# A change to a kernel

A Trainium2 kernel in raw Bass. Each change is traced through the code before it is run; then its result is given, and at the end why.

## The inputs

From the reference program:

~~~python
D_MODEL = 1024
BATCH = 1
SEQ = 512
DEPTH = 2
MLA_HEADS = 8
Q_LORA = 384
KV_LORA = 256
QK_NOPE = 64
QK_ROPE = 32
QK_HEAD = QK_NOPE + QK_ROPE
V_HEAD = 64
MLA_WIDTH = MLA_HEADS * V_HEAD
ROPE_BASE = 10000.0
Q_BLOCK = 128
POOL_WINDOWS = (2, 4, 8, 16)
POOL_GROUPS = len(POOL_WINDOWS)
POOL_WIDTH = 512
POOL_GC = POOL_WIDTH // POOL_GROUPS
N_BRANCHES = 2
IN_SPLITS = (Q_LORA, KV_LORA, QK_ROPE, POOL_WIDTH, N_BRANCHES * D_MODEL)
IN_WIDTH = sum(IN_SPLITS)
PEER_HEADS = 8
N_KEYS = 128
N_EXPERTS = N_KEYS * N_KEYS
PEER_KEY_DIM = 256
PEER_HALF = PEER_KEY_DIM // 2
PEER_TOPK = 16
PEER_CHUNK = 128
RMS_EPS = 1e-6
kernel_name = "hybrid_mla_pool_peer_encoder"
_drawn_inputs = setup_inputs
def setup_inputs(seed: int = 0) -> dict:
    key = jax.random.key(seed)
    ks = jax.random.split(key, 24)
    f32 = jnp.float32
    def nrm(k, shape, scale):
        return jax.random.normal(k, shape, f32) * scale
    def gain(k, shape):
        return 1.0 + 0.1 * jax.random.normal(k, shape, f32)
    L = DEPTH
    x = jax.random.normal(ks[0], (BATCH, SEQ, D_MODEL), f32)
    offsets = jax.random.randint(ks[1], (BATCH, 1), 0, 4096, dtype=jnp.int32)
    positions = jnp.arange(SEQ, dtype=jnp.int32)[None, :] + offsets
    return {
        "x": x,
        "positions": positions,
        "norm1_g": gain(ks[2], (L, D_MODEL)),
        "w_in": nrm(ks[3], (L, D_MODEL, IN_WIDTH), D_MODEL ** -0.5),
        "q_lora_g": gain(ks[4], (L, Q_LORA)),
        "kv_lora_g": gain(ks[5], (L, KV_LORA)),
        "w_uq": nrm(ks[6], (L, Q_LORA, MLA_HEADS * QK_HEAD), Q_LORA ** -0.5),
        "w_ukv": nrm(ks[7], (L, KV_LORA, MLA_HEADS * (QK_NOPE + V_HEAD)), KV_LORA ** -0.5),
        "q_head_g": gain(ks[8], (L, QK_HEAD)),
        "k_head_g": gain(ks[9], (L, QK_HEAD)),
        "w_o_mla": nrm(ks[10], (L, MLA_WIDTH, D_MODEL), MLA_WIDTH ** -0.5),
        "pool_w": nrm(ks[11], (L, POOL_GROUPS, POOL_GC, POOL_GC), POOL_GC ** -0.5),
        "pool_scale": gain(ks[12], (L, POOL_WIDTH)),
        "w_pool_out": nrm(ks[13], (L, POOL_WIDTH, D_MODEL), POOL_WIDTH ** -0.5),
        "gate_bias": nrm(ks[14], (L, N_BRANCHES, D_MODEL), 0.1),
        "w_out": nrm(ks[15], (L, D_MODEL, D_MODEL), D_MODEL ** -0.5),
        "norm2_g": gain(ks[16], (L, D_MODEL)),
        "peer_wq": nrm(ks[17], (L, D_MODEL, PEER_HEADS * PEER_KEY_DIM), D_MODEL ** -0.5),
        "peer_keys": nrm(ks[18], (L, PEER_HEADS, 2, N_KEYS, PEER_HALF), PEER_HALF ** -0.5),
        "peer_u": nrm(ks[19], (L, N_EXPERTS, D_MODEL), D_MODEL ** -0.5),
        "peer_v": nrm(ks[20], (L, N_EXPERTS, D_MODEL), PEER_HEADS ** -0.5),
    }
def setup_inputs(seed=0):
    import zlib
    import numpy as np
    out = dict(_drawn_inputs(seed))
    spreads = {}
    factors = {}
    for name, (base, spread) in spreads.items():
        noise = np.random.default_rng([zlib.crc32(name.encode()), seed]).standard_normal(out[name].shape)
        drawn = base * np.exp(spread * noise) if base else spread * noise
        out[name] = __import__('jax').numpy.asarray(drawn.astype(out[name].dtype))
    for name, factor in factors.items():
        out[name] = (out[name] * factor).astype(out[name].dtype)
    return out
~~~

## The kernel

This version passes the check below. Parts that the changes do not touch are left out, as marked.

~~~python
from contextlib import ExitStack
import numpy as np
import concourse.bass as bass
from concourse import mybir
ACT = mybir.ActivationFunctionType
ALU = mybir.AluOpType
AX = mybir.AxisListType.X
F32 = mybir.dt.float32
F32R = mybir.dt.float32r
U32 = mybir.dt.uint32
I32 = mybir.dt.int32
P = 128
LAYERS = 2
SEQ = 512
D = 1024
TT = SEQ // P
KD = D // P
HEADS, NOPE, ROPE, VH = 8, 64, 32, 64
QK = NOPE + ROPE
HALF = ROPE // 2
Q_LORA, KV_LORA = 384, 256
QT_, KVT = Q_LORA // P, KV_LORA // P
GROUPS = 4
# ... lines 24 to 28 left out
J_C, J_P, J_KPE, J_UQ, J_UKV, J_POOL, J_WPO = 0, 5, 9, 10, 13, 15, 16
# ... lines 30 to 32 left out
V_N1, V_N2, V_QG, V_KVG, V_PS, V_GB, V_QH, V_KH, V_ALL = 0, 8, 16, 19, 21, 25, 41, 42, 43
TB = 64
NTB = SEQ // TB
PER = dict(
# ... lines 37 to 43 stand in the diff
    mix_high=8, key_scores=16, key_scores_taken=16, best_shifted=1, best_exp=1, choice_ready=1,
    choice_transposed=3, onehots_ready=128, routed=128, routing_taken=128, routing_stored0=64,
    routing_stored1=64, v_loaded0=1024, v_loaded1=1024, v_high=128, v_low=128, gelu_done=128, weighted=128,
    weighted_high=128, weighted_low=128, routing_loaded0=512, routing_loaded1=512, output_product=512,
    residual_added=8 + 512,
    gelu_stored0=256, gelu_stored1=256, gelu_stored2=256, gelu_stored3=256, gelu_loaded0=256, gelu_loaded1=256,
)
STARTS = dict(low_part=2, block_used=4, residual_added=1, weighted=4, v_low=2, head_stored=1, key_scores=2,
              key_scores_taken=2, routing_stored0=1, routing_stored1=1, output_product=9, gelu_done=2,
              routed=2, routing_taken=2, gate_applied=2)
def program(nc, x, pos, inv_freq, ident, edge, vecs, stream, peer_keys, peer_u, peer_v, out):
# ... lines 55 to 57 left out
    with ctx:
        def sb(name, shape, dt=F32):
            return ctx.enter_context(nc.sbuf_tensor(name, shape, dt))
        X = sb("X", [P, TT, D])
        XH = sb("XH", [P, KD, SEQ], F32R)
        XL = sb("XL", [P, KD, SEQ], F32R)
        RAW = sb("RAW", [P, 2, 1024])
        RH = sb("RH", [P, 4, 1024], F32R)
        RL = sb("RL", [P, 4, 1024], F32R)
        IDN = sb("IDN", [P, P])
        IOTA = sb("IOTA", [P, P])
        ONES = sb("ONES", [P, 1])
        EDGE = sb("EDGE", [P, GROUPS, 2, PAD])
        VEC = sb("VEC", [P, V_ALL])
        COS = sb("COS", [P, TT, HALF])
# ... lines 73 to 78 stand in the diff
        start = nc.sbuf_base - size
        def at(name, offset, shape, dt=F32):
            n = 4
            for s in shape[1:]:
                n *= s
            assert offset + n <= size, name
            return nc.alloc_sbuf_tensor_at(name, shape, dt, offset=start + offset)
        K = 1024
        CH = at("CH", 0, [P, 5, SEQ], F32R)
        CL = at("CL", 10 * K, [P, 5, SEQ], F32R)
# ... lines 89 to 92 left out
        XS = at("XS", 20 * K, [P, TT, D])
# ... lines 94 to 100 left out
        GATE = at("GATE", 36 * K, [P, 2, SEQ])
# ... lines 102 to 115 left out
        YH = at("YH", 36 * K, [P, GROUPS, SEQ], F32R)
        YL = at("YL", 44 * K, [P, GROUPS, SEQ], F32R)
        OH = at("OH", 52 * K, [P, GROUPS, SEQ], F32R)
        OL = at("OL", 60 * K, [P, GROUPS, SEQ], F32R)
        SQC = at("SQC", 68 * K, [P, 5, SEQ])
        GAB = at("GAB", 68 * K, [P, 2 * KD, SEQ])
# ... lines 122 to 127 stand in the diff
        CAND = at("CAND", 14 * K, [P, TT, 256])
        CW = at("CW", 18 * K, [P, TT, 256])
        EQ = at("EQ", 22 * K, [P, TT, TOPK, TOPK])
# ... lines 131 to 157 left out
        PS = ctx.enter_context(nc.psum_tensor("PS", [P, 8, 512], F32))
# ... lines 159 to 166 left out
        S = type("Sems", (), sems)
        def count(layer, name, n):
            return layer * PER[name] + n + STARTS.get(name, 0)
        def apart(engine):
            engine.sem_inc(passed, 1)
        block = ctx.enter_context(nc.Block())
        @block.sync
        def _(sp):
# ... lines 175 to 177 left out
            sp.dma_start(IDN[:], ident).then_inc(const_in, 16)
            sp.dma_start(EDGE[:].rearrange("p g e c -> p (g e c)"), edge).then_inc(const_in, 16)
            with sp.Fori(0, LAYERS) as l:
# ... lines 181 to 183 left out
                sp.dma_start(VEC[:], vecs[l]).then_inc(S.vectors_loaded, 16)
                with sp.Fori(0, J_WQ // 4) as i:
                    for k in range(4):
                        sp.wait_ge(S.low_part, count(l, "low_part", 4 * i + k - 1))
                        load_block(stream[l, 4 * i + k], k % 2)
                def load_query(n, q, slot):
                    sp.wait_ge(S.low_part, count(l, "low_part", n - 1))
                    load_block(stream[l, J_WQ + q], slot)
                def load_experts(n, c, slot):
                    sp.wait_ge(S.low_part, count(l, "low_part", n - 1))
# ... lines 194 to 272 left out
        def _(pe):
            pe.wait_ge(iota_made, 1)
            pe.wait_ge(const_in, 80)
            with pe.Fori(0, LAYERS) as l:
                def passes(acc, sh, sl, mh, ml, first, last):
                    pe.matmul(acc, sh, mh, start=first, stop=False)
                    pe.matmul(acc, sh, ml, start=False, stop=False)
                    return pe.matmul(acc, sl, mh, start=False, stop=last)
                def by_columns(bank, slot, ks=range(KD)):
                    for k in ks:
                        w = slice(k * P, (k + 1) * P)
                        m = passes(PS[:, bank, :], RH[:, slot, w], RL[:, slot, w], XH[:, k, :], XL[:, k, :],
                                   k == 0, k == KD - 1)
                    return m
# ... lines 287 to 296 stand in the diff
                for j in range(J_C, J_P):
                    if j >= 2:
                        pe.wait_ge(S.taken_by_dve, count(l, "taken_by_dve", j - 1))
                    pe.wait_ge(S.low_part, count(l, "low_part", j + 1))
                    by_columns(2 * (j % 2), j % 4).then_inc(S.block_used, 1)
                for j in range(J_P, J_KPE):
                    pe.wait_ge(S.taken_by_dve, count(l, "taken_by_dve", min(j - 1, 5)))
                    if j >= 7:
# ... lines 305 to 317 stand in the diff
                    for col, js in ((t, range(QT_)), (4 + t, range(QT_, QT_ + KVT))):
                        for j in js:
# ... lines 320 to 374 stand in the diff
                    for a in range(2):
                        h = 2 * pair + a
                        gate = J_GATE + 4 * pair + 2 * a
                        pe.wait_ge(S.head_sliced, count(l, "head_sliced", h + 1))
                        pe.wait_ge(S.head_stored, count(l, "head_stored", h))
                        for t in range(TT):
                            pe.transpose(PS[0:QK, 0, t * P:(t + 1) * P], QSL[:, t, :], IDN[:])
                        pe.wait_ge(S.taken_by_act, count(l, "taken_by_act", 8 + 2 * h))
                        for t in range(TT):
                            m = pe.transpose(PS[0:QK, 1, t * P:(t + 1) * P], KSL[:, t, :], IDN[:])
                        m.then_inc(S.head_transposed, 1)
                        pe.wait_ge(S.low_part, count(l, "low_part", gate + 1))
                        by_columns(6, 2 * a).then_inc(S.block_used, 1)
                        pe.wait_ge(S.head_high, count(l, "head_high", h + 1))
                        pe.wait_ge(S.head_low, count(l, "head_low", h + 1))
                        for t in range(TT):
                            tok = slice(t * P, (t + 1) * P)
                            passes(PS[:, 2 + t, :], QH[0:QK, tok], QL[0:QK, tok], KH[0:QK, :], KL[0:QK, :],
                                   True, True).then_inc(S.head_scores, 1)
                        pe.wait_ge(S.low_part, count(l, "low_part", gate + 2))
                        by_columns(1, 2 * a + 1, range(0, 4))
                        for t in range(TT):
                            by_columns(1, 2 * a + 1, range(4 + t, 5 + t))
                            pe.wait_ge(S.head_exp, count(l, "head_exp", 4 * h + t + 1))
                            if t == 1:
                                pe.wait_ge(S.taken_by_act, count(l, "taken_by_act", 8 + 2 * h + 1))
                            if t >= 2:
                                pe.wait_ge(S.probs_taken, count(l, "probs_taken", 4 * h + t - 1))
                            for k in range(TT):
                                m = pe.transpose(PS[:, 7 - t % 2, k * P:(k + 1) * P], PR[:, t, k * P:(k + 1) * P], IDN[:])
                            m.then_inc(S.probs_transposed, 1)
                        pe.wait_ge(S.probs_transposed, count(l, "probs_transposed", 4 * h + 4))
                        pe.sem_inc(S.block_used, 1)
                        pe.wait_ge(S.probs_taken, count(l, "probs_taken", 4 * h + 4))
                        for t in range(TT):
                            for k in range(TT):
                                m = pe.matmul(PS[:, 0, t * VH:(t + 1) * VH], PT[:, k, t * P:(t + 1) * P],
                                              KV[:, k, bass.ds(h * P + NOPE, VH)], start=k == 0, stop=k == TT - 1)
                        m.then_inc(S.head_output, 1)
                pe.wait_ge(S.head_stored, count(l, "head_stored", HEADS))
                for w in range(4):
                    for t in range(TT):
                        m = pe.transpose(PS[:, 4 + w, t * P:(t + 1) * P], O[:, t, w * P:(w + 1) * P], IDN[:])
                    m.then_inc(S.attn_transposed, 1)
                pe.wait_ge(S.attn_low, count(l, "attn_low", 4))
                pe.wait_ge(S.taken_by_act, count(l, "taken_by_act", 24))
                for j in range(J_WO, J_WOUT):
# ... lines 422 to 428 stand in the diff
                pe.wait_ge(S.mix_full, count(l, "mix_full", 8))
                pe.wait_ge(mix_low, l * 8 + 8)
                for j in range(J_WOUT, J_WQ):
                    pe.wait_ge(S.low_part, count(l, "low_part", j + 1))
                    h, kk = divmod(j - J_WOUT, 4)
                    for t in range(TT):
                        for i in range(2):
                            k, w, tok = 2 * kk + i, slice(i * 512, (i + 1) * 512), slice(t * P, (t + 1) * P)
                            m = passes(PS[:, 4 * h + t, :], XH[:, k, tok], XL[:, k, tok],
                                       RH[:, j % 4, w], RL[:, j % 4, w], k == 0, k == KD - 1)
                    m.then_inc(S.block_used, 1)
# ... lines 440 to 442 left out
                def fill(f, n, slot, bank, ks=range(KD)):
                    if ks[0] == 0:
                        pe.wait_ge(S.gelu_done, count(l, "gelu_done", f - 1))
                        pe.wait_ge(S.low_part, count(l, "low_part", n + 1))
                    m = by_columns(bank, slot, ks)
                    if ks[-1] == KD - 1:
                        m.then_inc(S.block_used, 1)
                def query(n, k, block, slot, fills):
                    pe.wait_ge(S.low_part, count(l, "low_part", block + 1))
                    by_columns(2 * (k % 2), slot).then_inc(S.block_used, 1)
                    for a in fills[:1]:
                        fill(*a)
                    pe.wait_ge(S.taken_by_act, count(l, "taken_by_act", 24 + n + 1))
# ... lines 456 to 490 left out
                def hidden(it, m):
                    c = FILLED + 4 * it + m
                    pe.wait_ge(S.gelu_done, count(l, "gelu_done", c - 3))
                    pe.wait_ge(S.low_part, count(l, "low_part", J_U + c + 1))
                    by_columns(m, m).then_inc(S.block_used, 1)
                def output(it, pair):
# ... lines 497 to 499 left out
                    for o in range(8):
                        t, h = divmod(o, 2)
                        pe.wait_ge(S.residual_added, count(l, "residual_added", 8 + 8 * g + o - 3))
                        for i in range(2):
                            s, tok, w = 2 * (pair % 2) + i, slice(t * P, (t + 1) * P), slice(h * 512, (h + 1) * 512)
# ... lines 505 to 521 left out
        def _(act):
# ... lines 523 to 526 left out
            with act.Fori(0, LAYERS) as l:
                def hi(i, j):
                    n = 4 * i + j
                    act.wait_ge(sems[f"block_loaded{j % 2}"], 16 * (l * (JOBS // 2) + 2 * i + j // 2 + 1))
                    act.wait_ge(S.block_used, count(l, "block_used", n - 3))
                    act.activation(RH[:, j % 4, :], RAW[:, j % 2, :], ACT.Copy).then_inc(S.high_part, 1)
                def norm(n):
                    for t in range(TT):
                        m = act.activation(XS[:, t, :], X[:, t, :], ACT.Square, accum_out=NRM[:, 0, t:t + 1])
                    m.then_inc(S.squares_summed, 1)
                    act.wait_ge(S.variance_inverted, count(l, "variance_inverted", n + 1))
                    act.activation(NRM[:, 2, :], NRM[:, 1, :], ACT.Sqrt).then_inc(S.rms_ready, 1)
# ... lines 539 to 545 stand in the diff
                norm(0)
                hi(0, 0)
                hi(0, 1)
                split_norm(0, V_N1)
                for j in range(J_C, J_P):
                    hi(0, j + 2)
                    act.wait_ge(S.block_used, count(l, "block_used", j + 1))
                    act.activation(CH[:, j, :], PS[:, 2 * (j % 2), :], ACT.Copy,
                                   scale=VEC[:, V_QG + j:V_QG + j + 1])
                    act.activation(SQC[:, j, :], PS[:, 2 * (j % 2), :], ACT.Square).then_inc(S.latent_squared, 1)
                for j in range(J_P, J_KPE):
                    hi(0, j + 2)
# ... lines 558 to 590 stand in the diff
                with act.Fori(0, HEADS // 2) as pair:
                    for a in range(2):
                        h = 2 * pair + a
                        def gate(m):
# ... lines 595 to 602 stand in the diff
                                       scale=VEC[0:QK, V_KH:V_KH + 1]).then_inc(S.head_high, 1)
                        gate(0)
                        for t in range(TT):
                            act.wait_ge(S.head_max, count(l, "head_max", 4 * h + t + 1))
                            act.activation(PR[:, t, :], PS[:, 2 + t, :], ACT.Exp, bias=NMX[:, t:t + 1],
                                           accum_out=RSM[:, t:t + 1]).then_inc(S.head_exp, 1)
                        gate(1)
                for w in range(4):
                    act.wait_ge(S.attn_transposed, count(l, "attn_transposed", w + 1))
                    act.activation(OH[:, w, :], PS[:, 4 + w, :], ACT.Copy).then_inc(S.attn_high, 1)
                for j in range(J_WO, J_WOUT):
                    hi(0, j + 2)
                    for m in range(2):
                        n = 2 * (j - J_WO) + m
                        act.wait_ge(S.mix_full, count(l, "mix_full", n + 1))
                        act.activation(XH[:, n, :], T2[:, n % 2, :], ACT.Copy).then_inc(S.mix_high, 1)
                for j in range(J_WOUT, J_WQ):
                    hi(0, j + 2)
# ... lines 621 to 623 left out
                def take_query(n, k, block):
                    act.wait_ge(S.block_used, count(l, "block_used", block + 1))
                    act.wait_ge(S.key_scores, count(l, "key_scores", n - 1))
                    act.activation(QF[:, k % 2, :], PS[:, 2 * (k % 2), :], ACT.Copy).then_inc(S.taken_by_act, 1)
                def fill_gelu(f, n, turn, slot):
                    act.wait_ge(S.block_used, count(l, "block_used", n + 1))
# ... lines 630 to 653 left out
                act.activation(GW[:], BV[:], ACT.Exp).then_inc(S.best_exp, 1)
                with act.Fori(0, NTB // 2) as b:
                    for k in range(8):
# ... lines 657 to 660 left out
                        for n in range(4):
                            act.wait_ge(S.routed, count(l, "routed", 32 * b + 4 * k + n + 1))
                            tok = 16 * (k % 4) + 4 * n
                            act.activation(STAGE[s][:, :, tok:tok + 4], PS[:, 4 + n % 2, :].rearrange("p (t i) -> p i t", t=4),
                                           ACT.Copy).then_inc(S.routing_taken, 1)
                        f = 32 + 8 * b + k
                        fill_gelu(f, J_U + f, 8 + 2 * b + k // 4, k % 4)
                def position(it, q, last=False):
# ... lines 669 to 671 left out
                    act.activation(VHI[:, q % 4, :], VRAW[:, q % 2, :], ACT.Copy).then_inc(S.v_high, 1)
                    if new:
                        act.wait_ge(S.block_used, count(l, "block_used", J_U + FILLED + 4 * it + m + 1))
# ... lines 675 to 679 left out
                    act.activation(WHI[:, q % 4, :], WF[:, q % 2, :], ACT.Copy).then_inc(S.weighted_high, 1)
# ... lines 681 to 688 left out
        def _(dve):
# ... lines 690 to 713 left out
            dve.tensor_scalar(TURN, ROTC[:, 1], top, -2 * np.pi, ALU.is_gt, ALU.mult)
            dve.drain()
            dve.tensor_tensor(ROTC[:, 1], ROTC[:, 1], TURN, ALU.add)
# ... lines 717 to 720 left out
            with dve.Fori(0, LAYERS) as l:
                def norm(n):
                    dve.wait_ge(S.squares_summed, count(l, "squares_summed", n + 1))
                    dve.tensor_scalar(NRM[:, 0, :], NRM[:, 0, :], 1.0 / D, EPS, ALU.mult, ALU.add)
                    dve.drain()
                    dve.reciprocal(NRM[:, 1, :], NRM[:, 0, :]).then_inc(S.variance_inverted, 1)
                    dve.wait_ge(S.rms_ready, count(l, "rms_ready", n + 1))
                    for t in range(TT):
                        m = dve.tensor_scalar(XS[:, t, :], X[:, t, :], NRM[:, 2, t:t + 1], None, ALU.mult)
                    m.then_inc(S.rows_normed, 1)
# ... lines 731 to 741 stand in the diff
                    m = dve.memset(PADDED[:, g, PAD + SEQ:], 0.0)
                dve.drain()
                for j in range(J_C, J_P):
# ... lines 745 to 757 stand in the diff
                    bufs = (WA, WB)
                    dve.tensor_tensor(WA[:, 1:528], src[:, 1:528], src[:, 0:527], ALU.add)
                    dve.drain()
                    have = 0
                    lo_i, hi_i = 1, 528
                    for step in range(g):
# ... lines 764 to 766 left out
                        dve.tensor_tensor(b[:, lo_i:hi_i], a[:, lo_i - d:hi_i - d], a[:, lo_i + d:hi_i + d], ALU.add)
# ... lines 768 to 770 left out
                    dve.tensor_tensor(win[:, PAD:2 * PAD], win[:, PAD:2 * PAD], EDGE[:, g, 0, :], ALU.mult)
                    dve.tensor_tensor(win[:, SEQ:SEQ + PAD], win[:, SEQ:SEQ + PAD], EDGE[:, g, 1, :], ALU.mult)
                    dve.drain()
                    other = bufs[1 - have]
                    dve.scalar_tensor_tensor(other[:, 0:SEQ], win[:, PAD:PAD + SEQ], 0.5 ** (g + 1),
                                             src[:, PAD:PAD + SEQ], ALU.mult, ALU.subtract)
# ... lines 777 to 779 left out
                    m = dve.tensor_tensor(MIXL[:, g, :], other[:, 0:SEQ], MIXH[:, g, :].bitcast(F32), ALU.subtract)
                    if g == GROUPS - 1:
                        m.then_inc(S.window_means, 1)
# ... lines 783 to 789 stand in the diff
                sinq = SIN[:].unsqueeze(2).to_broadcast([P, TT, HEADS, HALF])
                def rotate(x1, x2, cos, sin, r):
                    dve.tensor_tensor(r[0], x1, cos, ALU.mult)
                    dve.tensor_tensor(r[1], x2, sin, ALU.mult)
                    dve.tensor_tensor(r[2], x1, sin, ALU.mult)
                    dve.tensor_tensor(r[3], x2, cos, ALU.mult)
                    dve.drain()
                    dve.tensor_tensor(x1, r[0], r[1], ALU.subtract)
                    dve.tensor_tensor(x2, r[2], r[3], ALU.add)
# ... lines 799 to 801 left out
                rotate(KPE[:, :, 0:HALF], KPE[:, :, HALF:ROPE], COS[:], SIN[:],
# ... lines 803 to 805 left out
                dve.tensor_tensor(SQT[:], qv, qv, ALU.mult)
# ... lines 807 to 809 left out
                dve.tensor_tensor(SQT[:, :, 0:NOPE], kn, kn, ALU.mult)
                dve.tensor_tensor(ROT[:, 0, 0:TT * ROPE].rearrange("p (t e) -> p t e", t=TT), KPE[:], KPE[:], ALU.mult)
                dve.drain()
                dve.tensor_reduce(SMALL[:, 160:192], SQT[:, :, 0:NOPE], AX, ALU.add)
                dve.tensor_reduce(KPS, ROT[:, 0, 0:TT * ROPE].rearrange("p (t e) -> p t e", t=TT), AX, ALU.add)
                dve.drain()
                sk = SMALL[:, 160:192].rearrange("p (t h) -> p t h", t=TT)
                dve.tensor_tensor(sk, sk, KPS.unsqueeze(2).to_broadcast([P, TT, HEADS]), ALU.add)
                dve.drain()
                dve.tensor_scalar(SMALL[:, 128:192], SMALL[:, 128:192], 1.0 / QK, EPS, ALU.mult, ALU.add)
                dve.drain()
                dve.reciprocal(SMALL[:, 128:192], SMALL[:, 128:192]).then_inc(S.heads_variance, 1)
                dve.wait_ge(S.heads_rms, count(l, "heads_rms", 1))
                apart(dve)
                def slice_head(h):
                    def head_scale(r, n):
                        return r[:, :, bass.ds(h, 1)].to_broadcast([P, TT, n])
                    dve.tensor_tensor(QSL[:], Q[:, :, bass.ds(h, 1), :].rearrange("p t o e -> p (t o) e"),
                                      head_scale(RQ, QK), ALU.mult)
                    dve.tensor_tensor(KSL[:, :, 0:NOPE], KV[:, :, bass.ds(h * P, NOPE)], head_scale(RK, NOPE), ALU.mult)
                    dve.tensor_tensor(KSL[:, :, NOPE:QK], KPE[:], head_scale(RK, ROPE), ALU.mult).then_inc(S.head_sliced, 1)
                def head(h, last=False):
                    dve.wait_ge(S.head_high, count(l, "head_high", h + 1))
                    dve.scalar_tensor_tensor(QL[0:QK, :], PS[0:QK, 0, :], GQS[0:QK, :], QH[0:QK, :].bitcast(F32),
                                             ALU.mult, ALU.subtract)
                    dve.scalar_tensor_tensor(KL[0:QK, :], PS[0:QK, 1, :], VEC[0:QK, V_KH:V_KH + 1],
                                             KH[0:QK, :].bitcast(F32), ALU.mult, ALU.subtract).then_inc(S.head_low, 1)
                    if not last:
                        slice_head(h + 1)
                    for t in range(TT):
                        dve.wait_ge(S.head_scores, count(l, "head_scores", 4 * h + t + 1))
                        dve.tensor_reduce(NMX[:, t:t + 1], PS[:, 2 + t, :], AX, ALU.max, negate=True).then_inc(S.head_max, 1)
                    for t in range(TT):
                        dve.wait_ge(S.probs_transposed, count(l, "probs_transposed", 4 * h + t + 1))
                        dve.tensor_copy(PT[:, :, t * P:(t + 1) * P],
                                        PS[:, 7 - t % 2, :].rearrange("p (k q) -> p k q", k=TT)).then_inc(S.probs_taken, 1)
                    dve.wait_ge(S.head_exp, count(l, "head_exp", 4 * h + 4))
                    dve.reciprocal(RIN, RSM)
                    dve.drain()
                    dve.wait_ge(S.head_output, count(l, "head_output", h + 1))
                    dve.tensor_tensor(O[:, :, bass.ds(h * VH, VH)],
                                      PS[:, 0, 0:TT * VH].rearrange("p (t e) -> p t e", t=TT),
                                      RIN.unsqueeze(2).to_broadcast([P, TT, VH]), ALU.mult).then_inc(S.head_stored, 1)
                    dve.drain()
                slice_head(0)
                with dve.Fori(0, HEADS // 2 - 1) as pair:
                    head(2 * pair)
                    head(2 * pair + 1)
                head(HEADS - 2)
                head(HEADS - 1, last=True)
                for w in range(4):
                    dve.wait_ge(S.attn_high, count(l, "attn_high", w + 1))
                    dve.tensor_tensor(OL[:, w, :], PS[:, 4 + w, :], OH[:, w, :].bitcast(F32), ALU.subtract).then_inc(S.attn_low, 1)
                dve.wait_ge(S.gate_applied, count(l, "gate_applied", 2 * KD))
                for j in range(J_WO, J_WOUT):
                    dve.wait_ge(S.block_used, count(l, "block_used", j + 1))
                    for m in range(2):
                        n = 2 * (j - J_WO) + m
                        dve.tensor_tensor(T2[:, m, :], PS[:, 2 * (j % 2) + m, :], GAB[:, n, :], ALU.mult)
                        dve.drain()
                        dve.tensor_tensor(T2[:, m, :], T2[:, m, :], GAB[:, KD + n, :], ALU.add).then_inc(S.mix_full, 1)
                        dve.wait_ge(S.mix_high, count(l, "mix_high", n + 1))
                        dve.tensor_tensor(XL[:, n, :], T2[:, m, :], XH[:, n, :].bitcast(F32), ALU.subtract).then_inc(mix_low, 1)
                    dve.drain()
                    dve.engine_nop().then_inc(S.taken_by_dve, 1)
                for j in range(J_WOUT, J_WQ):
                    h, kk = divmod(j - J_WOUT, 4)
                    if kk == 3:
                        dve.wait_ge(S.block_used, count(l, "block_used", j + 1))
                        for t in range(TT):
                            w = slice(h * 512, (h + 1) * 512)
                            dve.tensor_tensor(X[:, t, w], PS[:, 4 * h + t, :], X[:, t, w], ALU.add).then_inc(S.residual_added, 1)
# ... lines 882 to 945 left out
                dve.tensor_tensor(gw, gw, BS[:, 1, :].unsqueeze(2).to_broadcast([P, TT * PH, TOPK]),
                                  ALU.mult).then_inc(S.choice_ready, 1)
# ... lines 948 to 951 left out
                with dve.Fori(0, 64) as i:
                    for s in range(2):
                        dve.wait_ge(S.routed, count(l, "routed", 2 * i + s - 1))
                        for t in range(4):
                            tok = 8 * i + 4 * s + t
# ... lines 957 to 960 left out
                def add_outputs(g, first):
                    for o in range(first, first + 4):
# ... lines 963 to 965 left out
                        dve.tensor_tensor(X[:, t, w], PS[:, 4 + o % 4, :], X[:, t, w], ALU.add).then_inc(S.residual_added, 1)
                def position(it, q, first=False):
# ... lines 968 to 975 left out
                    dve.tensor_tensor(WF[:, q % 2, :].rearrange("p (b t) -> p b t", b=NTB),
                                      gelu.rearrange("p (b t) -> p b t", b=NTB),
                                      GC[:, new, :, q % 2, :], ALU.mult).then_inc(S.weighted, 1)
# ... lines 979 to 996 left out
        def _(pool):
            for name, value in STARTS.items():
                pool.sem_inc(sems[name], value)
            pool.iota(IOTA[:], [[1, P]], base=0, channel_multiplier=0,
                      allow_small_or_imprecise_dtypes=True).then_inc(iota_made, 1)
            with pool.Fori(0, LAYERS) as l:
                def low(i, k):
                    pool.wait_ge(S.high_part, count(l, "high_part", 4 * i + k + 1))
                    pool.tensor_tensor(RL[:, k % 4, :], RAW[:, k % 2, :], RH[:, k % 4, :].bitcast(F32),
                                       ALU.subtract).then_inc(S.low_part, 1)
# ... lines 1007 to 1011 left out
                pool.wait_ge(S.latent_summed, count(l, "latent_summed", 1))
                apart(pool)
                pool.memset(GAB[:, 0:KD, :], 1.0)
                pool.drain()
                with pool.Fori(0, 4) as i:
                    for k in range(4):
                        low(i, J_GATE + k + 2)
# ... lines 1019 to 1025 stand in the diff
                    for k in range(4):
                        low(i, k)
def laid_out(x, positions, norm1_g, w_in, q_lora_g, kv_lora_g, w_uq, w_ukv, q_head_g, k_head_g,
             w_o_mla, pool_w, pool_scale, w_pool_out, gate_bias, w_out, norm2_g,
# ... lines 1030 to 1033 left out
    cols = lambda w, a, b: w[:, :, a:b].reshape(L, KD, P, (b - a) // P, P).transpose(0, 3, 2, 1, 4).reshape(L, -1, P, D)
    p0 = Q_LORA + KV_LORA + ROPE
    stream[:, J_C:J_P] = cols(w_in, 0, Q_LORA + KV_LORA)
    stream[:, J_P:J_KPE] = cols(w_in, p0, p0 + 512)
    stream[:, J_KPE, :, :KD * ROPE] = w_in[:, :, Q_LORA + KV_LORA:p0].reshape(L, KD, P, ROPE).transpose(0, 2, 1, 3).reshape(L, P, -1)
    stream[:, J_POOL, :, :512] = pool_w.transpose(0, 2, 1, 3).reshape(L, P, 512)
# ... lines 1040 to 1042 left out
    stream[:, J_UQ:J_UKV, :, :768] = w_uq.reshape(L, QT_, P, 768)
# ... lines 1044 to 1048 left out
    for at, a in ((V_N1, norm1_g), (V_N2, norm2_g), (V_QG, q_lora_g), (V_KVG, kv_lora_g), (V_PS, pool_scale),
                  (V_GB, gate_bias.reshape(L, -1))):
# ... lines 1051 to 1084 left out
~~~

## The check

Each version is built for the chip and then run in the instruction-level simulator with its race detector on. The run must end, and the outputs must be finite and agree with the reference within bounds. A version can fail by a data race, a semaphore race, a deadlock, NaN or inf, wrong values, a read of memory that it has not written, or a refusal by the build. The simulator fills memory that was never written with NaN and refuses most reads of bytes that still belong to an earlier tile. The race detector takes semaphore waits and drains, with what follows from them, as order. Queue order serves between TensorE's matmuls and transposes, except in the row-tile case below; on another engine it does not order a compute instruction's write after an earlier compute instruction's read, whatever the distance. It also counts as data races, when nothing orders them, two engines on one PSUM bank and 32-partition quadrant, reads included; two matmuls from different row tiles of one tiling mode into one bank and quadrant; and two Pool instructions in which different Q7 cores both read or both write the same 16 partitions, the cores being counted from each operand's start partition. A wait on an engine's compute instruction covers its earlier compute instructions. Most reads of SBUF or PSUM bytes last written under another tensor's name are refused, padding included.

## Change 1, to the kernel above

~~~diff
--- before.py
+++ after.py
@@ -37,7 +37,7 @@
     vectors_loaded=16, keys_loaded=16, block_loaded0=16 * JOBS // 2, block_loaded1=16 * JOBS // 2,
     high_part=JOBS, low_part=JOBS, block_used=JOBS, squares_summed=2, variance_inverted=2, rms_ready=2,
     rows_normed=2, norm_transposed=2 * KD, norm_high=2 * KD, norm_low=2 * KD, taken_by_act=40,
-    taken_by_dve=10, latent_squared=5, latent_summed=1, latent_variance=1, latent_rms=1, window_means=1,
+    taken_by_dve=10, latent_squared=5, latent_summed=1, latent_variance=1, latent_rms=1, kpe_taken=1, kpe_transposed=1, window_means=1,
     pool_high=4, pool_low=4, qkv_product=8, qkv_taken=8, heads_variance=1, heads_rms=1, head_sliced=8,
     head_transposed=8, head_high=8, head_low=8, gate_applied=16, head_scores=32, head_max=32, head_exp=32, probs_transposed=32,
     probs_taken=32, head_output=8, head_stored=8, attn_transposed=4, attn_high=4, attn_low=4, mix_full=8,
@@ -73,6 +73,7 @@
         SIN = sb("SIN", [P, TT, HALF])
         NRM = sb("NRM", [P, 3, TT])
         CN = sb("CN", [P, 3, 8])
+        NGB = sb("NGB", [P, 2 * KD])
         GQS = sb("GQS", [P, 1])
         size = 117 * 1024
         sb("arena", [P, size // 4])
@@ -122,6 +123,7 @@
         Q = at("Q", 100 * K, [P, TT, HEADS, QK])
         T2 = at("T2", 100 * K, [P, 2, SEQ])
         KPE = at("KPE", 112 * K, [P, TT, ROPE])
+        KPT = at("KPT", 114 * K, [P, SEQ])
         KEYS = at("KEYS", 0, [P, 2 * PH * NK])
         QF = at("QF", 8 * K, [P, 2, SEQ])
         SW = at("SW", 12 * K, [P, TT, NK])
@@ -287,10 +289,10 @@
                 def transpose_norm(n):
                     pe.wait_ge(S.rows_normed, count(l, "rows_normed", n + 1))
                     for k in range(KD):
-                        if k >= 2:
-                            pe.wait_ge(S.norm_low, count(l, "norm_low", KD * n + k - 1))
+                        if k >= 4:
+                            pe.wait_ge(S.norm_low, count(l, "norm_low", KD * n + k - 3))
                         for t in range(TT):
-                            m = pe.transpose(PS[:, k % 2, t * P:(t + 1) * P], XS[:, t, k * P:(k + 1) * P], IDN[:])
+                            m = pe.transpose(PS[:, k % 4, t * P:(t + 1) * P], XS[:, t, k * P:(k + 1) * P], IDN[:])
                         m.then_inc(S.norm_transposed, 1)
                     pe.wait_ge(S.norm_low, count(l, "norm_low", KD * (n + 1)))
                 transpose_norm(0)
@@ -305,13 +307,10 @@
                         pe.wait_ge(S.taken_by_act, count(l, "taken_by_act", j - 6))
                     pe.wait_ge(S.low_part, count(l, "low_part", j + 1))
                     by_columns(2 * (j % 2), j % 4).then_inc(S.block_used, 1)
-                pe.wait_ge(S.taken_by_act, count(l, "taken_by_act", 3))
                 pe.wait_ge(S.low_part, count(l, "low_part", J_KPE + 1))
-                for t in range(TT):
-                    for k in range(KD):
-                        s, tok, w = J_KPE % 4, slice(t * P, (t + 1) * P), slice(k * ROPE, (k + 1) * ROPE)
-                        m = passes(PS[:, 2, t * ROPE:(t + 1) * ROPE], XH[:, k, tok], XL[:, k, tok],
-                                   RH[:, s, w], RL[:, s, w], k == 0, k == KD - 1)
+                for k in range(KD):
+                    s, w = J_KPE % 4, slice(k * ROPE, (k + 1) * ROPE)
+                    m = passes(PS[0:ROPE, 4, :], RH[:, s, w], RL[:, s, w], XH[:, k, :], XL[:, k, :], k == 0, k == KD - 1)
                 m.then_inc(S.block_used, 1)
                 pe.wait_ge(S.latent_squared, count(l, "latent_squared", 5))
                 for t in range(TT):
@@ -320,55 +319,63 @@
                             m = pe.matmul(PS[:, 7, col:col + 1], SQC[:, j, t * P:(t + 1) * P], ONES[:],
                                           start=j == js[0], stop=j == js[-1])
                 m.then_inc(S.latent_summed, 1)
+                pe.wait_ge(S.kpe_taken, count(l, "kpe_taken", 1))
+                for t in range(TT):
+                    m = pe.transpose(PS[:, 5, t * ROPE:(t + 1) * ROPE], KPT[0:ROPE, t * P:(t + 1) * P], IDN[0:ROPE, 0:ROPE])
+                m.then_inc(S.kpe_transposed, 1)
                 pe.wait_ge(S.taken_by_act, count(l, "taken_by_act", 4))
-                pe.wait_ge(S.taken_by_dve, count(l, "taken_by_dve", 6))
-                pe.wait_ge(S.low_part, count(l, "low_part", J_UKV))
-                for t in range(TT):
-                    if t >= 2:
-                        pe.wait_ge(S.qkv_taken, count(l, "qkv_taken", t - 1))
-                    tok = slice(t * P, (t + 1) * P)
-                    for h in range(2):
-                        for k in range(QT_):
+                for k in range(QT_):
+                    pe.wait_ge(S.low_part, count(l, "low_part", J_UQ + k + 1))
+                    for t in range(TT):
+                        if k == 0 and t == 2:
+                            pe.wait_ge(S.taken_by_dve, count(l, "taken_by_dve", 6))
+                        if k == 0 and t == 3:
+                            pe.wait_ge(S.latent_variance, count(l, "latent_variance", 1))
+                        tok, s = slice(t * P, (t + 1) * P), (J_UQ + k) % 4
+                        for h in range(2):
                             w = slice(h * 384, (h + 1) * 384)
-                            m = passes(PS[:, 2 * (t % 2) + h, 0:384], CH[:, k, tok], CL[:, k, tok],
-                                       RH[:, (J_UQ + k) % 4, w], RL[:, (J_UQ + k) % 4, w], k == 0, k == QT_ - 1)
-                    m.then_inc(S.qkv_product, 1)
+                            m = passes(PS[:, 2 * t + h, 0:384], CH[:, k, tok], CL[:, k, tok],
+                                       RH[:, s, w], RL[:, s, w], k == 0, k == QT_ - 1)
+                        if k == QT_ - 1:
+                            m.then_inc(S.qkv_product, 1)
+                    if k < QT_ - 1:
+                        m.then_inc(S.block_used, 1)
                 pe.wait_ge(S.qkv_product, count(l, "qkv_product", 4))
-                pe.sem_inc(S.block_used, QT_)
+                pe.sem_inc(S.block_used, 1)
                 pe.wait_ge(S.low_part, count(l, "low_part", J_UKV + 2))
                 for t in range(TT):
-                    pe.wait_ge(S.qkv_taken, count(l, "qkv_taken", t + 3))
+                    pe.wait_ge(S.qkv_taken, count(l, "qkv_taken", t + 1))
                     tok = slice(t * P, (t + 1) * P)
                     for h in range(2):
                         for k in range(KVT):
                             w = slice(h * 512, (h + 1) * 512)
-                            m = passes(PS[:, 2 * (t % 2) + h, :], CH[:, QT_ + k, tok], CL[:, QT_ + k, tok],
+                            m = passes(PS[:, 2 * t + h, :], CH[:, QT_ + k, tok], CL[:, QT_ + k, tok],
                                        RH[:, (J_UKV + k) % 4, w], RL[:, (J_UKV + k) % 4, w], k == 0, k == KVT - 1)
                     m.then_inc(S.qkv_product, 1)
                 pe.wait_ge(S.qkv_product, count(l, "qkv_product", 8))
                 pe.sem_inc(S.block_used, KVT)
-                pe.wait_ge(S.latent_variance, count(l, "latent_variance", 1))
+                pe.wait_ge(S.qkv_taken, count(l, "qkv_taken", 6))
                 pe.wait_ge(S.window_means, count(l, "window_means", 1))
                 pe.wait_ge(S.low_part, count(l, "low_part", J_POOL + 1))
                 for g in range(GROUPS):
                     w = slice(g * P, (g + 1) * P)
-                    m = passes(PS[:, 4 + g, :], RH[:, J_POOL % 4, w], RL[:, J_POOL % 4, w],
+                    m = passes(PS[:, g, :], RH[:, J_POOL % 4, w], RL[:, J_POOL % 4, w],
                                MIXH[:, g, :], MIXL[:, g, :], True, True)
                 m.then_inc(S.block_used, 1)
                 pe.wait_ge(S.pool_low, count(l, "pool_low", 4))
                 pe.wait_ge(S.qkv_taken, count(l, "qkv_taken", 8))
-                def two_tiles(j, mh, ml):
+                def two_tiles(j, mh, ml, bank):
                     for h in range(2):
                         for k in range(4):
                             w = slice((h * 4 + k) * P, (h * 4 + k + 1) * P)
-                            m = passes(PS[:, 2 * (j % 2) + h, :], RH[:, j % 4, w], RL[:, j % 4, w],
+                            m = passes(PS[:, bank + 2 * (j % 2) + h, :], RH[:, j % 4, w], RL[:, j % 4, w],
                                        mh[:, k, :], ml[:, k, :], k == 0, k == 3)
                     m.then_inc(S.block_used, 1)
                 for j in range(J_WPO, J_GATE):
                     if j >= J_WPO + 2:
                         pe.wait_ge(S.taken_by_act, count(l, "taken_by_act", 4 + j - J_WPO - 1))
                     pe.wait_ge(S.low_part, count(l, "low_part", j + 1))
-                    two_tiles(j, YH, YL)
+                    two_tiles(j, YH, YL, 4)
                 pe.wait_ge(S.taken_by_act, count(l, "taken_by_act", 8))
                 apart(pe)
                 with pe.Fori(0, HEADS // 2) as pair:
@@ -422,7 +429,7 @@
                     if j >= J_WO + 2:
                         pe.wait_ge(S.taken_by_dve, count(l, "taken_by_dve", 7 + j - J_WO - 2))
                     pe.wait_ge(S.low_part, count(l, "low_part", j + 1))
-                    two_tiles(j, OH, OL)
+                    two_tiles(j, OH, OL, 0)
                 pe.wait_ge(S.taken_by_dve, count(l, "taken_by_dve", 10))
                 pe.wait_ge(S.norm_low, count(l, "norm_low", KD + 0))
                 pe.wait_ge(S.mix_high, count(l, "mix_high", 8))
@@ -539,7 +546,7 @@
                 def split_norm(n, gain):
                     for k in range(KD):
                         act.wait_ge(S.norm_transposed, count(l, "norm_transposed", KD * n + k + 1))
-                        act.activation(XH[:, k, :], PS[:, k % 2, :], ACT.Copy,
+                        act.activation(XH[:, k, :], PS[:, k % 4, :], ACT.Copy,
                                        scale=VEC[:, gain + k:gain + k + 1]).then_inc(S.norm_high, 1)
                 act.wait_ge(S.vectors_loaded, count(l, "vectors_loaded", 16))
                 act.wait_ge(S.residual_added, count(l, "residual_added", 0))
@@ -558,33 +565,35 @@
                     act.wait_ge(S.block_used, count(l, "block_used", j + 1))
                     act.activation(PADDED[:, j - J_P, PAD:PAD + SEQ], PS[:, 2 * (j % 2), :],
                                    ACT.Copy).then_inc(S.taken_by_act, 1)
-                hi(0, J_KPE + 2)
+                for j in (11, 12, 13):
+                    hi(0, j)
+                act.wait_ge(S.block_used, count(l, "block_used", J_KPE + 1))
+                act.activation(KPT[0:ROPE, :], PS[0:ROPE, 4, :], ACT.Copy).then_inc(S.kpe_taken, 1)
                 act.wait_ge(S.latent_variance, count(l, "latent_variance", 1))
                 act.activation(CN[:, 2, :], CN[:, 1, :], ACT.Sqrt).then_inc(S.latent_rms, 1)
-                for j in (12, 13):
-                    hi(0, j)
+                hi(0, 14)
                 for t in range(TT):
                     act.wait_ge(S.qkv_product, count(l, "qkv_product", t + 1))
                     act.activation(Q[:, t].rearrange("p (x h) e -> p x (h e)", x=2),
-                                   PS[:, 2 * (t % 2):2 * (t % 2) + 2, 0:384], ACT.Copy,
+                                   PS[:, 2 * t:2 * t + 2, 0:384], ACT.Copy,
                                    scale=CN[:, 2, t:t + 1]).then_inc(S.qkv_taken, 1)
-                for j in (14, 15, 16):
+                for j in (15, 16):
                     hi(0, j)
                 for t in range(TT):
                     act.wait_ge(S.qkv_product, count(l, "qkv_product", t + 5))
                     act.activation(KV[:, t, :].rearrange("p (x e) -> p x e", x=2),
-                                   PS[:, 2 * (t % 2):2 * (t % 2) + 2, :], ACT.Copy,
+                                   PS[:, 2 * t:2 * t + 2, :], ACT.Copy,
                                    scale=CN[:, 2, 4 + t:5 + t]).then_inc(S.qkv_taken, 1)
                 hi(0, J_POOL + 2)
                 act.wait_ge(S.block_used, count(l, "block_used", J_POOL + 1))
                 for g in range(GROUPS):
-                    act.activation(YH[:, g, :], PS[:, 4 + g, :], ACT.Copy,
+                    act.activation(YH[:, g, :], PS[:, g, :], ACT.Copy,
                                    scale=VEC[:, V_PS + g:V_PS + g + 1]).then_inc(S.pool_high, 1)
                 for j in range(J_WPO, J_GATE):
                     hi(0, j + 2)
                     act.wait_ge(S.block_used, count(l, "block_used", j + 1))
                     n = KD + 2 * (j - J_WPO)
-                    act.activation(GAB[:, n:n + 2, :], PS[:, 2 * (j % 2):2 * (j % 2) + 2, :],
+                    act.activation(GAB[:, n:n + 2, :], PS[:, 4 + 2 * (j % 2):6 + 2 * (j % 2), :],
                                    ACT.Copy).then_inc(S.taken_by_act, 1)
                 act.wait_ge(S.heads_variance, count(l, "heads_variance", 1))
                 act.activation(SMALL[:, 0:64], SMALL[:, 128:192], ACT.Sqrt).then_inc(S.heads_rms, 1)
@@ -595,8 +604,8 @@
                             hi(pair, J_GATE + 2 * a + m + 2)
                             act.wait_ge(S.block_used, count(l, "block_used", J_GATE + 2 * h + m + 1))
                             act.wait_ge(S.gate_applied, count(l, "gate_applied", 2 * h + m - 1))
-                            act.activation(GATE[:, m, :], PS[:, 6 - 5 * m, :], ACT.Sigmoid,
-                                           bias=VEC[:, bass.ds(V_GB + 2 * h + m, 1)]).then_inc(S.taken_by_act, 1)
+                            act.activation(GATE[:, m, :], PS[:, 6 - 5 * m, :], ACT.Exp, scale=-1.0,
+                                           bias=NGB[:, bass.ds(2 * h + m, 1)]).then_inc(S.taken_by_act, 1)
                         act.wait_ge(S.head_transposed, count(l, "head_transposed", h + 1))
                         act.activation(QH[0:QK, :], PS[0:QK, 0, :], ACT.Copy, scale=GQS[0:QK, :])
                         act.activation(KH[0:QK, :], PS[0:QK, 1, :], ACT.Copy,
@@ -731,11 +740,12 @@
                 def split_norm(n, gain):
                     for k in range(KD):
                         dve.wait_ge(S.norm_high, count(l, "norm_high", KD * n + k + 1))
-                        dve.scalar_tensor_tensor(XL[:, k, :], PS[:, k % 2, :], VEC[:, gain + k:gain + k + 1],
+                        dve.scalar_tensor_tensor(XL[:, k, :], PS[:, k % 4, :], VEC[:, gain + k:gain + k + 1],
                                                  XH[:, k, :].bitcast(F32), ALU.mult, ALU.subtract).then_inc(S.norm_low, 1)
                 dve.wait_ge(S.vectors_loaded, count(l, "vectors_loaded", 16))
                 dve.tensor_scalar(GQS[:], VEC[:, V_QH:V_QH + 1], QK ** -0.5, None, ALU.mult)
                 norm(0)
+                dve.tensor_scalar(NGB[:], VEC[:, V_GB:V_GB + 2 * KD], -1.0, None, ALU.mult)
                 split_norm(0, V_N1)
                 for g in range(GROUPS):
                     dve.memset(PADDED[:, g, 0:PAD], 0.0)
@@ -745,13 +755,13 @@
                     dve.wait_ge(S.latent_squared, count(l, "latent_squared", j + 1))
                     dve.scalar_tensor_tensor(CL[:, j, :], PS[:, 2 * (j % 2), :], VEC[:, V_QG + j:V_QG + j + 1],
                                              CH[:, j, :].bitcast(F32), ALU.mult, ALU.subtract).then_inc(S.taken_by_dve, 1)
-                dve.wait_ge(S.block_used, count(l, "block_used", J_KPE + 1))
-                dve.tensor_copy(KPE[:].rearrange("p t e -> p (t e)"), PS[:, 2, 0:TT * ROPE]).then_inc(S.taken_by_dve, 1)
                 dve.wait_ge(S.latent_summed, count(l, "latent_summed", 1))
                 dve.tensor_scalar(CN[:, 0, 0:4], PS[:, 7, 0:4], 1.0 / Q_LORA, EPS, ALU.mult, ALU.add)
                 dve.tensor_scalar(CN[:, 0, 4:8], PS[:, 7, 4:8], 1.0 / KV_LORA, EPS, ALU.mult, ALU.add)
                 dve.drain()
                 dve.reciprocal(CN[:, 1, :], CN[:, 0, :]).then_inc(S.latent_variance, 1)
+                dve.wait_ge(S.kpe_transposed, count(l, "kpe_transposed", 1))
+                dve.tensor_copy(KPE[:].rearrange("p t e -> p (t e)"), PS[:, 5, 0:TT * ROPE]).then_inc(S.taken_by_dve, 1)
                 dve.wait_ge(S.taken_by_act, count(l, "taken_by_act", 4))
                 for g in range(GROUPS):
                     src = PADDED[:, g, :]
@@ -783,7 +793,7 @@
                     dve.drain()
                 for g in range(GROUPS):
                     dve.wait_ge(S.pool_high, count(l, "pool_high", g + 1))
-                    dve.scalar_tensor_tensor(YL[:, g, :], PS[:, 4 + g, :], VEC[:, V_PS + g:V_PS + g + 1],
+                    dve.scalar_tensor_tensor(YL[:, g, :], PS[:, g, :], VEC[:, V_PS + g:V_PS + g + 1],
                                              YH[:, g, :].bitcast(F32), ALU.mult, ALU.subtract).then_inc(S.pool_low, 1)
                 dve.wait_ge(S.qkv_taken, count(l, "qkv_taken", 8))
                 cosq = COS[:].unsqueeze(2).to_broadcast([P, TT, HEADS, HALF])
@@ -1019,7 +1029,9 @@
                         n = 4 * i + k
                         pool.wait_ge(S.taken_by_act, count(l, "taken_by_act", 8 + n + 1))
                         gab = GAB[:, bass.ds(n, 1), :].rearrange("p o t -> p (o t)")
-                        pool.tensor_tensor(gab, gab, GATE[:, k % 2, :], ALU.mult).then_inc(S.gate_applied, 1)
+                        pool.tensor_scalar(GATE[:, k % 2, :], GATE[:, k % 2, :], 1.0, None, ALU.add)
+                        pool.drain()
+                        pool.tensor_tensor(gab, gab, GATE[:, k % 2, :], ALU.divide).then_inc(S.gate_applied, 1)
                 low(0, J_WO + 2)
                 low(0, J_WO + 3)
                 with pool.Fori(J_WO // 4 + 1, JOBS // 4) as i:
~~~

### Trace

1. Hunks in order.
- PER gains `kpe_taken=1, kpe_transposed=1`.
- New `NGB` [P,16]; new `KPT` at 114K of the arena, 2 KiB.
- `transpose_norm`: banks k%2 become k%4, with the wait moved.
- KPE product: now [32,512] into bank 4, partitions 0-31; the `taken_by_act` 3 wait is dropped.
- PE transposes KPT into bank 5. UQ loops k outside t over banks 0-7. UKV uses banks 2t+h. Pool projection moves to banks 0-3, WPO to banks 4-7; WO stays at 0-3.
- ACT: matching banks, `hi` order, KPT copy, gate as Exp(-x-b).
- DVE: matching banks, NGB, KPE copied from bank 5 after the latent statistics.
- Pool: GATE + 1, drain, divide.

2. Norm banks. With k=4 the wait is `norm_low` KD*n+1, so bank 0's k=0 has been read by DVE; k=7 waits for 4, so k=3 in bank 3 has been read. DVE reads k only after `norm_high` k+1, so ACT's read is covered too. ACT and DVE both index k%4. For n=1 the banks 2 and 3 held WOUT sums; DVE's residual adds read them before the later DVE instruction that increments `rows_normed`, which PE waits on. After the last trip PE waits for all `norm_low`, so j=1 in bank 2 is free.

3. KPE product. `passes(PS[0:ROPE, 4, :], RH[:, s, w], ..., XH[:, k, :], ...)`: stationary [128,32], moving [128,512], output [32,512], fp32 2 KiB, exactly one bank. The sum is rope by token, the transpose of the old layout. Is bank 4 free? In layer 1 its previous readers are DVE's `add_outputs`, which come before the norm PE waited on. In layer 0 there is no earlier user in the printed lines. The dropped `taken_by_act` 3 guarded bank 2, and nothing here touches bank 2.

4. RH slots around it. Real counts after removing STARTS: hi n needs `block_used` n-3. hi 11 needs 8, hi 12 needs 9, hi 13 needs 10, which is KPE's own increment. KPE needs low 9, hence hi 9, issued in the J_P loop. Load 13 needs 12 lows, and low 11 needs hi 11, already issued. So ACT reaches `block_used` J_KPE+1=10 without a cycle.

5. KPT. ACT writes KPT[0:32,:] from bank 4 and increments `kpe_taken`; PE waits for it, then reads KPT[0:32, 128-column slice] with IDN[0:32,0:32] into PS[:,5,32t:32t+32]. Shapes: in [32,128], out [128,32], as out = in.T @ identity. All four transposes sit on row group 0, so no two different row tiles meet in bank 5. Each overwrites its own columns and nothing accumulates there.
Bytes: Q ends at 112K, KPE takes 512 bytes there, KPT ends at 116K under 117K. Whether another tensor live at this moment lies at 114-116K is in left-out lines, so this stays unsettled; the printed tensors do not reach it.

6. DVE order. The removed `block_used` J_KPE+1 wait guarded the old bank 2 read. DVE now does CN, increments `latent_variance`, waits `kpe_transposed`, copies KPE, making `taken_by_dve` 6. PE issues `latent_summed` before waiting on `kpe_taken`, and ACT needs nothing from DVE for KPT, so this chain has no cycle. The five CL steps give 1-5 and KPE gives 6, as before.

7. UQ. k=0: t=0 uses banks 0,1; t=1 banks 2,3; both freed by `taken_by_act` 4 and the earlier `taken_by_dve` 5. t=2 uses 4,5: KPT's read is covered by `kpe_taken`, bank 5's read by `taken_by_dve` 6. t=3 uses 6,7: bank 7's statistics read is closed by `latent_variance`. Eight open groups stand in eight banks, each started at k==0, so no `first_mm` clears another's bits; the Trainium skill's PSUM page limits the clearing to the output's bank.
`block_used`: 10 after KPE, 11 after k=0, 12 after k=1, 13 by `sem_inc` after `qkv_product` 4. The two earlier increments ride on matmuls, and matmuls complete in program order.

8. Could ACT's earlier `hi(0, 14)` block? It needs 11, given after k=0. That pass needs low 10 (hi 10), DVE's 6 and `latent_variance`: all ahead of hi 14 on ACT, or elsewhere. k=1 and k=2 need lows 11 and 12, hence hi 11, 12, issued. hi 14 writes slot 2, whose reader was block 10. Then Q takes 1-4; hi 15 needs 12, hi 16 needs 13, given before UKV. UKV needs low 14, satisfied by hi 14. No cycle.

9. UKV and later. t waits `qkv_taken` t+1, the Q take of banks 2t, 2t+1. Pool projection into 0-3 waits 6: four Q takes plus KV t=0 and 1, exactly those banks. WPO in 4-7 follows `qkv_taken` 8. j=16 uses 4,5; 17 uses 6,7; 18 waits `taken_by_act` 5; 19 waits 6. ACT reads 4:6 or 6:8 accordingly. Banks 0-3 are clear for heads because PE waited `pool_low` 4, after ACT's `pool_high`; banks 4-7 by `taken_by_act` 8.

10. Gate. Exp(-x-b), plus 1, then gab divided by it equals gab times the sigmoid. NGB column 2h+m is minus VEC column V_GB+2h+m; 16 columns, 25 to 40. DVE writes NGB before the instruction signalling `latent_variance`, which ACT awaits. Its rewrite in layer 1 follows `squares_summed`, an ACT signal later than the gate reads. Pre-activations are of order one, so exp stays finite.
Pool: n waits `taken_by_act` 8+n+1, changes GATE[n%2] in place, drains, divides, increments. ACT's rewrite of the slot waits for n-1 applications, covering gate n-2. All start at partition 0, so the Q7 cores match. Operands are SBUF, as Pool requires. Whether Pool takes `ALU.divide` the Trainium skill does not say.

11. Space in bytes: X, XH, XL 49152; RAW 8192; RH, RL 32768; IDN, IOTA 1024; EDGE 256 (528 = SEQ + 2*8); VEC, COS, SIN, NRM, CN, ONES, GQS about 840; NGB 64; arena 119808. About 212100, with small padding near 212200, against about 208 KiB. The 64 bytes fit, unless hidden constants take the remainder.

12. Weighing. No printed line leads to a failure. The riskiest new access is the t=2 UQ write of bank 5 against DVE's KPE read, closed by `pe.wait_ge(S.taken_by_dve, count(l, "taken_by_dve", 6))`. Residual doubt lies in KPT's hidden neighbours and the Pool divide. The forecast is a pass.

Verdict before the run: it passes the check (chance of passing: 77 in 100).

### Result

The version was refused by the build.

~~~text
AssertionError: tensor_tensor on nc.gpsimd: divide with in0 dt.float32, in1 dt.float32 and out dt.float32 has no Pool-engine datapath: with a floating-point out the Pool engine runs only pow, or add, subtract and mult on floating-point inputs (neuron-cc: NCC_IBIR766 "the Pool engine only supports pow/add/subtract/mult for float TensorTensor", or NCC_IXCG966 / NCC_IXCG083 when in0 is a 32- or 64-bit integer); use nc.vector.tensor_tensor
  line 1094, in kernel: program(nc, out=out, **aps)
  line 1006, in program: @block.gpsimd
  line 1034, in _: pool.tensor_tensor(gab, gab, GATE[:, k % 2, :], ALU.divide).then_inc(S.gate_applied, 1)
~~~

## Trying a fix

The build stops at `pool.tensor_tensor(gab, gab, GATE[:, k % 2, :], ALU.divide)`: both inputs and the output are dt.float32, and for a floating-point output Pool's tensor_tensor has only pow, add, subtract and mult. The change replaced `ALU.mult` by `ALU.divide` there. Step 10 doubted the operation without settling it. The other printed Pool tensor_tensor, in `low`, subtracts and is legal. The repair must still form GAB/(1 + exp(-x-b)) on Pool. The message allows pow, so raising the sum to -1 and multiplying gives the same quotient. The exponent needs a one-column tensor. Keeping the work on Pool preserves `gate_applied`; moving the reciprocal to Vector would need another handshake. A wait or an explicit drain must separate the dependent instructions.

~~~diff
--- before.py
+++ after.py
@@ -75,4 +75,5 @@
         CN = sb("CN", [P, 3, 8])
         NGB = sb("NGB", [P, 2 * KD])
+        MINUS_ONE = sb("MINUS_ONE", [P, 1])
         GQS = sb("GQS", [P, 1])
         size = 117 * 1024
@@ -1008,4 +1009,6 @@
             for name, value in STARTS.items():
                 pool.sem_inc(sems[name], value)
+            pool.memset(MINUS_ONE[:], -1.0)
+            pool.drain()
             pool.iota(IOTA[:], [[1, P]], base=0, channel_multiplier=0,
                       allow_small_or_imprecise_dtypes=True).then_inc(iota_made, 1)
@@ -1032,5 +1035,8 @@
                         pool.tensor_scalar(GATE[:, k % 2, :], GATE[:, k % 2, :], 1.0, None, ALU.add)
                         pool.drain()
-                        pool.tensor_tensor(gab, gab, GATE[:, k % 2, :], ALU.divide).then_inc(S.gate_applied, 1)
+                        pool.tensor_tensor(GATE[:, k % 2, :], GATE[:, k % 2, :],
+                                           MINUS_ONE[:].to_broadcast([P, SEQ]), ALU.pow)
+                        pool.drain()
+                        pool.tensor_tensor(gab, gab, GATE[:, k % 2, :], ALU.mult).then_inc(S.gate_applied, 1)
                 low(0, J_WO + 2)
                 low(0, J_WO + 3)
~~~

Pow and mult are both named as legal, the base exceeds 1, and drains order memset, add, pow and multiply. `gate_applied` still increments once per gate, after the last read of its slot, and every operand starts at partition 0. MINUS_ONE adds one small column to a nearly full memory. Remaining risks are the broadcast exponent, a hidden tensor sharing KPT's bytes, and races that the build refusal hid. A pass remains more likely. Chance of passing: 76 in 100.

The patched version failed with a data race.

~~~text
RaceCondition: Single-core race (core 0)
READ(CN) without proper synchronization with prior op WRITE(CN) which is Activation instruction #45, but this READ is only synchronized with Activation instructions through #44.
Prior Instruction I-5435 : ACT Activation wait:S[latent_variance]>=R[Activation_tmp_5432] out=[dt.float32@CN_set+16:[[24, 128], [1, 8]]] in=[dt.float32@CN_set+8:[[24, 128], [1, 8]], 0, 1, 0] func=ActivationFunctionType.Sqrt  update:S[latent_rms]++1
Current Instruction I-5450 : ACT Activation wait:S[qkv_product]>=R[Activation_tmp_5447] out=[dt.float32@Q_78_set:[[3072, 128], [1, 768]]] in=[dt.float32@PS_set:[[4096, 128], [512, 2], [1, 384]], 0, dt.float32@CN_set+16:[[24, 128], [1, 1]], 0] func=ActivationFunctionType.Copy  update:S[qkv_taken]++1
~~~

### A second try, on top of the first

The build refusal is gone, and a fault it hid shows. ACT instruction #45, the Sqrt, writes CN[:, 2, :] (CN+16); the Q copy reads it as scale, synchronized only through #44. Both run on ACT, and its queue order does not serve. Before the change, `hi` 12 followed the Sqrt, and the product waited for `low_part` J_UKV, 13 blocks, so `hi` 12, Pool's low, PE and `qkv_product` brought the order back. The change moves `hi` 12 before the Sqrt, and UQ still needs only 13 lows; `hi` 14 follows the Sqrt but no UQ product needs it. The repair must make ACT wait for the Sqrt's completion, which `latent_rms` signals. One wait before the Q loop also covers KV's scales and keeps the new `hi` order.

~~~diff
--- before.py
+++ after.py
@@ -574,4 +574,5 @@
                 act.activation(CN[:, 2, :], CN[:, 1, :], ACT.Sqrt).then_inc(S.latent_rms, 1)
                 hi(0, 14)
+                act.wait_ge(S.latent_rms, count(l, "latent_rms", 1))
                 for t in range(TT):
                     act.wait_ge(S.qkv_product, count(l, "qkv_product", t + 1))
~~~

The Sqrt raises `latent_rms` once per layer, with no entry in STARTS, so the count matches. The wait follows the Sqrt in the queue and cannot deadlock; the next layer's increment is ordered after it. Later CN reads inherit that order. Remaining doubts are KPT's hidden neighbours and any later race not yet reached, since the detector stopped here. The Pool gate also has yet to run. A pass is likely. Chance of passing: 80 in 100.

The patched version passed the check.

The run confirms that pow and mult on Pool build and agree with the reference, and that waiting on `latent_rms` orders the Sqrt before the scale reads; it also clears the doubt about KPT's neighbours for the check. The patch cures both faults for the check. It keeps the exponential gate on Pool but gives up the single divide for a pow, a second drain and a multiply. The patched version was not run on a chip.

## Why change 1 failed

Pool's floating-point tensor_tensor takes only the operations that the build names. Before the change the gate arrived finished from `ACT.Sigmoid`, and Pool only multiplied.

The second rule is that a read on ACT of what an earlier ACT instruction wrote needs a semaphore path or a drain; program order is not enough. In the version before, that path existed by way of a block split after the Sqrt, and the reordered `hi` calls removed it.

On a chip. The build refuses this version, so no program exists and nothing reaches a chip.

On a chip. The build refuses this version, so no program exists and nothing reaches a chip.

The trace in hindsight. Step 10 reached the line that the build refuses, proved its arithmetic equal to the sigmoid, and left the operation open; step 12 then weighed it as a residual doubt. Step 12's sentence "No printed line leads to a failure" is false: the printed divide stops the build, and the printed order of the `hi` calls leads to the race on CN. The printed code marked the risk: this was the one `ALU.divide` shown on any engine, and the printed Pool tensor_tensor calls before it used `ALU.subtract` and `ALU.mult`. "Operands are SBUF, as Pool requires" answers where the data may lie, not which operation the engine runs.

Step 8 followed the moved `hi` calls for deadlock only. It listed what the UQ passes need and noted that `hi(0, 14)` is not among it, but did not ask what then ordered `CN[:, 2, t:t + 1]` after the Sqrt. The printed lines held the answer: no wait on `latent_rms` appears among them, so the order had to come from somewhere else. The bank order in steps 7 and 9 holds.

To carry over. When a change gives Pool's tensor_tensor a new operation on floating-point data, check the operation itself against what that engine runs (here pow, add, subtract and mult) as well as the operands' memory. When a change moves instructions across a producer, check each later read of its result on the same engine for a remaining semaphore path or drain, and not only the waits for a cycle.
